# A change to a kernel

A Trainium2 kernel in raw Bass for eight cores. Each change is traced through the code before it is run; then its result is given, and at the end why.

## The inputs

From the reference program:

~~~python
D_MODEL = 1024
BATCH = 8
SEQ = 2048
DEPTH = 1
CHUNK = 64
Q_BLOCK = 128
HEAD_DIM = 64
N_HEADS_DIFF = D_MODEL // 256
DIFF_V_DIM = 2 * HEAD_DIM
N_HEADS_CHUNK = D_MODEL // 128
LEFT_CHUNKS = 8
BAND = (LEFT_CHUNKS + 1) * CHUNK
REL_CLIP = 128
N_MEM = 256
N_HEADS_MEM = 4
MEM_HEAD_DIM = D_MODEL // N_HEADS_MEM
D_FF = 4 * D_MODEL
ROPE_THETA = 10000.0
LN_EPS = 1e-5
NEG_INF = -1e30
DEEPNORM_ALPHA = (2.0 * DEPTH) ** 0.25
DEEPNORM_BETA = (8.0 * DEPTH) ** -0.25
W_DIFF_QK = N_HEADS_DIFF * 2 * HEAD_DIM
W_DIFF_V = N_HEADS_DIFF * DIFF_V_DIM
W_CHUNK = N_HEADS_CHUNK * HEAD_DIM
MIX_WIDTH = W_DIFF_V + W_CHUNK
IN_SPLITS = [W_DIFF_QK, W_DIFF_QK, W_DIFF_V, W_CHUNK, W_CHUNK, W_CHUNK]
IN_WIDTH = sum(IN_SPLITS)
def setup_inputs(seed: int = 0) -> dict:
    key = jax.random.key(seed)
    ks = jax.random.split(key, 24)
    f32 = jnp.float32
    beta = DEEPNORM_BETA
    x = jax.random.normal(ks[0], (BATCH, SEQ, D_MODEL), f32)
    mem = jax.random.normal(ks[1], (BATCH, N_MEM, D_MODEL), f32)
    start = jax.random.randint(ks[2], (BATCH, 1), 0, 64, dtype=jnp.int32) * CHUNK
    positions = (start + jnp.arange(SEQ, dtype=jnp.int32)[None, :]).astype(jnp.int32)
    col_scale = jnp.concatenate([
        jnp.ones((2 * W_DIFF_QK,), f32), jnp.full((W_DIFF_V,), beta, f32),
        jnp.ones((2 * W_CHUNK,), f32), jnp.full((W_CHUNK,), beta, f32)])
    w_in = jax.random.normal(ks[3], (DEPTH, D_MODEL, IN_WIDTH), f32) * (D_MODEL ** -0.5) * col_scale
    diff_lambda = jax.random.normal(ks[4], (DEPTH, 4, HEAD_DIM), f32) * 0.1
    subln_g = 1.0 + 0.02 * jax.random.normal(ks[5], (DEPTH, DIFF_V_DIM), f32)
    rel_bias = 0.2 * jax.random.normal(ks[6], (DEPTH, N_HEADS_CHUNK, 2 * REL_CLIP + 1), f32)
    w_o = jax.random.normal(ks[7], (DEPTH, MIX_WIDTH, D_MODEL), f32) * (MIX_WIDTH ** -0.5) * beta
    ln1_g = 1.0 + 0.02 * jax.random.normal(ks[8], (DEPTH, D_MODEL), f32)
    ln1_b = 0.02 * jax.random.normal(ks[9], (DEPTH, D_MODEL), f32)
    w_mq = jax.random.normal(ks[10], (DEPTH, D_MODEL, D_MODEL), f32) * (D_MODEL ** -0.5)
    w_mk = jax.random.normal(ks[11], (DEPTH, D_MODEL, D_MODEL), f32) * (D_MODEL ** -0.5)
    w_mv = jax.random.normal(ks[12], (DEPTH, D_MODEL, D_MODEL), f32) * (D_MODEL ** -0.5) * beta
    w_mo = jax.random.normal(ks[13], (DEPTH, D_MODEL, D_MODEL), f32) * (D_MODEL ** -0.5) * beta
    ln2_g = 1.0 + 0.02 * jax.random.normal(ks[14], (DEPTH, D_MODEL), f32)
    ln2_b = 0.02 * jax.random.normal(ks[15], (DEPTH, D_MODEL), f32)
    w_up = jax.random.normal(ks[16], (DEPTH, D_MODEL, D_FF), f32) * (D_MODEL ** -0.5) * beta
    w_down = jax.random.normal(ks[17], (DEPTH, D_FF, D_MODEL), f32) * (D_FF ** -0.5) * beta
    ln3_g = 1.0 + 0.02 * jax.random.normal(ks[18], (DEPTH, D_MODEL), f32)
    ln3_b = 0.02 * jax.random.normal(ks[19], (DEPTH, D_MODEL), f32)
    return {"x": x, "mem": mem, "positions": positions, "w_in": w_in,
            "diff_lambda": diff_lambda, "subln_g": subln_g, "rel_bias": rel_bias,
            "w_o": w_o, "ln1_g": ln1_g, "ln1_b": ln1_b,
            "w_mq": w_mq, "w_mk": w_mk, "w_mv": w_mv, "w_mo": w_mo,
            "ln2_g": ln2_g, "ln2_b": ln2_b, "w_up": w_up, "w_down": w_down,
            "ln3_g": ln3_g, "ln3_b": ln3_b}
~~~

## The kernel

This version passes the check below. Parts that the changes do not touch are left out, as marked.

~~~python
import math
from contextlib import ExitStack
import numpy as np
import ml_dtypes
import concourse.bass as bass
import concourse.mybir as mybir
from concourse.bass_utils import run_bass_kernel_spmd
F32 = mybir.dt.float32
BF16 = mybir.dt.bfloat16
I32 = mybir.dt.int32
AF = mybir.ActivationFunctionType
ALU = mybir.AluOpType
S_LEN = 2048
D = 1024
NT = 16
NG = 4
KC = 8
ALPHA = 2.0 ** 0.25
LAMBDA_INIT = 0.8 - 0.6 * math.exp(0.0)
LN_EPS = 1e-5
MASK_NEG = -1.0e4
CW1 = 6.28125
CW2 = 2.0 * math.pi - 6.28125
TWO_PI = 2.0 * math.pi
ARENA_BYTES = 210944
DIFF_UNITS = [("d", g, h, i) for g in range(8) for h in range(4) for i in range(g + 1)]
def chunk_kts(G):
    return list(range(max(0, 4 * G - 4), 4 * G + 4))
def chunk_geom(G, kt):
    q0 = G * 512
    return max(0, q0 - 128 * kt), min(640, q0 + 512 - 128 * kt)
CHUNK_UNITS = [("c", G, hp, kt) for G in range(NG) for hp in range(4) for kt in chunk_kts(G)]
ATT = DIFF_UNITS + CHUNK_UNITS
N_DIFF = len(DIFF_UNITS)
ROPE = [(4 * half + c, G) for G in range(NG) for half in range(2) for c in range(4)]
BIASED = [m for m in range(N_DIFF, len(ATT)) if chunk_geom(ATT[m][1], ATT[m][3])[0] < 256]
def group_of(m):
    return ("do",) + ATT[m][1:3] if m < N_DIFF else ("co",) + ATT[m][1:3]
def opens(m):
    return m == 0 or group_of(m - 1) != group_of(m)
def closes(m):
    return m == len(ATT) - 1 or group_of(m + 1) != group_of(m)
def projection_order():
    o = [("ang",), ("wld", 0)] + [("xld", t) for t in range(4)] + [("wld", 1)]
    o += [("xld", t) for t in range(4, 8)] + [("wld", 2)]
    def tokens(G):
        first = [("xtr", 4 * G), ("xtr", 4 * G + 1), ("va", 4 * G), ("xtr", 4 * G + 2), ("va", 4 * G + 1),
                 ("xtr", 4 * G + 3), ("va", 4 * G + 2), ("va", 4 * G + 3)]
        return first + ([("xld", t) for t in range(4 * G + 8, 4 * G + 12)] if G < 2 else [])
    turned = []
    def heads(half, G, extra=()):
        extra = list(extra)
        out = []
        for c in range(4 * half, 4 * half + 4):
            out.append(("qk", c, G))
            if turned:
                out.append(("rot",) + turned[-1])
            turned.append((c, G))
            if extra:
                out.append(extra.pop(0))
        return out
    def later(G):
        return [("xtr", t) for t in range(4 * G, 4 * G + 4)], [("va", t) for t in range(4 * G, 4 * G + 4)]
    o += tokens(0)[:4] + [("sin",)] + tokens(0)[4:] + heads(0, 0) + [("lam",)] + tokens(1) + heads(1, 0)
    tr, va = later(2)
    o += heads(0, 1, tr) + va + heads(1, 1)
    tr, va = later(3)
    o += heads(0, 2, tr) + va + heads(1, 2) + heads(0, 3) + heads(1, 3)
    return o + [("vb", 0), ("rot",) + turned[-1], ("vb", 1), ("vb", 2)]
def fill_order():
    f = [(("vb", t), 1.72, 0) for t in range(3, NT)]
    for c in range(8, 16):
        f += [(("qk", c, G), 1.72, 0) for G in range(NG)]
    f += [(("mtr", mt), 0.45, 0) for mt in range(2)]
    f += [(("km", i), 1.76, 0) for i in range(4)] + [(("vt", i), 1.76, 0) for i in range(4)]
    for h in range(4):
        f += [(("wqt", 2 * h + i), 0.45, 0) for i in range(2)] + [(("kp", h, i), 0.44, 0) for i in range(4)]
    f += [(("vp", half, h, mt), 0.44, 0) for half in range(2) for h in range(4) for mt in range(2)]
    for G in range(2):
        behind = max(m for m in range(N_DIFF, len(ATT)) if ATT[m][1] == G) + 5
        f += [(("wo", t), 3.5, behind) for t in range(4 * G, 4 * G + 4)]
        if G == 0:
            f += [(("ln", 0, 0), 0.0, 0)] + [(("af", 0, t), 0.0, 0) for t in range(4)]
    return f
def attention_order():
    def scalar_us(m):
        if m < N_DIFF:
            return 0.75 if ATT[m][1] == ATT[m][3] else 0.98
        j0, j1 = chunk_geom(ATT[m][1], ATT[m][3])
        return 0.2 + 0.00167 * (j1 - j0) + (1.2 if closes(m) else 0.0)
    fill = fill_order()
    rate = sum(f[1] for f in fill) / sum(scalar_us(m) for m in range(len(ATT)))
    o = [("A", 0), ("A", 1)]
    owed = 0.0
    heads = 45
    for m in range(len(ATT)):
        while fill and fill[0][2] <= m and owed > (0.3 if opens(m) else 1.5) * fill[0][1]:
            unit, us, _ = fill.pop(0)
            o.append(unit)
            owed -= us
            heads -= 1
        o.append(("V", m))
        owed += rate * scalar_us(m)
        if m == 96:
            o.append(("bt",))
        if closes(m):
            n = [k for k in range(m + 1) if closes(k)]
            done = len(n)
            g, h = (done - 1) // 4, (done - 1) % 4
            if 1 <= g <= 8 and h < 3:
                o.append((("rs", "nm", "dt")[h], g - 1))
        if m + 2 == N_DIFF:
            while heads > 0:
                unit, us, _ = fill.pop(0)
                o.append(unit)
                owed -= us
                heads -= 1
        if m + 2 < len(ATT):
            o.append(("A", m + 2))
    return o + [f[0] for f in fill]
def cross_order():
    o = []
    def normal(ln, G):
        return [("ln", ln, G)] + [("af", ln, t) for t in range(4 * G, 4 * G + 4)]
    def scores(G, extra):
        s = [("S", G, 0), ("S", G, 1), ("z", G, 0), ("S", G, 2), ("z", G, 1), ("S", G, 3), ("z", G, 2)]
        return s + extra[:1] + [("z", G, 3)] + extra[1:]
    def turn(ln, G):
        return [("tr", ln, G, half) for half in range(2)]
    def values(G):
        return [("vo", t) for t in range(4 * G, 4 * G + 4)]
    wo = [("wo", t) for t in range(NT)]
    o += turn(0, 0) + normal(0, 1) + scores(0, wo[8:11]) + values(0) + normal(1, 0)
    o += turn(0, 1) + scores(1, wo[11:12] + normal(0, 2) + wo[12:14]) + values(1) + turn(1, 0) + normal(1, 1)
    o += turn(0, 2) + scores(2, wo[14:16] + normal(0, 3)) + values(2) + turn(1, 1) + normal(1, 2)
    o += turn(0, 3) + scores(3, turn(1, 2)) + values(3) + normal(1, 3)
    o += [("up", 0, G, j) for G in range(2) for j in range(4)] + turn(1, 3)
    return o
def mlp_order():
    o = [("up", 0, G, j) for G in (2, 3) for j in range(4)] + [("dn", 0, t) for t in range(NT)]
# ... lines 141 to 154 left out
ORDER = projection_order() + [("att",)] + attention_order() + [("pairs",)] + cross_order() + mlp_order()
BANK_OF = {f"b{i}": (i,) for i in range(8)}
BANK_OF.update({f"p{i}": (2 * i, 2 * i + 1) for i in range(4)})
def psum_plan():
    plan, before = {}, {}
# ... lines 160 to 162 left out
    def take(key, slot):
        used[slot] += 1
        plan[key] = (slot, used[slot])
        before[key] = sorted({holder[b] for b in BANK_OF[slot] if b in holder})
        for b in BANK_OF[slot]:
            holder[b] = (slot, used[slot])
    phase = "singles"
    for it in ORDER:
# ... lines 171 to 179 left out
        elif k in ("xtr", "va", "vb", "qk", "rot", "dt", "mtr", "km", "vt", "wqt", "kp", "vp", "wo", "tr", "S", "z", "vo",
                   "up", "dn"):
# ... lines 182 to 216 left out
def build_program():
    nc = bass.Bass("TRN2", target_bir_lowering=False)
    def din(name, shape, dt=F32):
        return nc.dram_tensor(name, list(shape), dt, kind="ExternalInput").ap()
# ... lines 221 to 239 left out
    out_d = nc.dram_tensor("out", [S_LEN, D], F32, kind="ExternalOutput").ap()
    plan, before = psum_plan()
    slot_of, turn_of_piece, opening, freed = weight_tables()
    with ExitStack() as st:
        AR = st.enter_context(nc.sbuf_tensor("arena", [128, ARENA_BYTES // 4], F32))
        PSALL = st.enter_context(nc.psum_tensor("psall", [128, 8 * 512], F32))
        PS = [PSALL[:, i * 512:(i + 1) * 512] for i in range(8)]
        def pspair(b0):
            return PSALL[:, b0 * 512:(b0 + 2) * 512].rearrange("p (t n) -> p t n", t=2)
        def sem(name):
            return st.enter_context(nc.semaphore(name))
        top = [0]
        def f32(n):
            a = (top[0] + 31) // 32 * 32
            top[0] = a + 4 * n
            assert top[0] <= ARENA_BYTES, top[0]
            return AR[:, a // 4:a // 4 + n]
        def bf16(n):
            return f32(n // 2).bitcast(BF16)
        def at(offset):
            top[0] = offset
        cf = f32(8)
        cb = bf16(256)
        ones_bf = bf16(128)
        smallf = f32(16)
        lnt = f32(32)
        st6 = f32(24).rearrange("p (r a b) -> p r a b", r=2, a=2)
# ... lines 267 to 277 left out
        XT = bf16(KC * S_LEN).rearrange("p (c t) -> p c t", c=KC)
        m_qk = top[0]
        at(m_xt)
        KP = bf16(8 * D).rearrange("p (c n) -> p c n", c=8)
        VP = bf16(8 * D).rearrange("p (c n) -> p c n", c=8)
        at(m_xt)
        HID = [bf16(8 * 512).rearrange("p (c t) -> p c t", c=8) for _ in range(NG)]
        at(m_qk)
        QKT = bf16(16 * S_LEN).rearrange("p (c t) -> p c t", c=16)
        m_va = top[0]
        def YC(c, a, b):
            return QKT[:, c if c < 4 else c + 4, a:b]
        VA = bf16(NT * 4 * 130).rearrange("p (t h e) -> p t h e", t=NT, h=4)
        m_vb = top[0]
        VB = bf16(NT * 512).rearrange("p (t n) -> p t n", t=NT)
# ... lines 293 to 296 left out
        PX = bf16(8 * 512).rearrange("p (c t) -> p c t", c=8)
# ... lines 298 to 305 left out
        q16 = [bf16(512) for _ in range(2)]
# ... lines 307 to 316 left out
        BT = bt_flat.rearrange("p (h j) -> p h j", h=8)
# ... lines 318 to 329 left out
        MB = bf16(2 * D).rearrange("p (t n) -> p t n", t=2)
        MEMT = bf16(KC * 256).rearrange("p (c t) -> p c t", c=KC)
        KT = bf16(KC * 256).rearrange("p (c t) -> p c t", c=KC)
        VT = bf16(KC * 256).rearrange("p (c t) -> p c t", c=KC)
        at(m_sp)
        WQT = [[bf16(1024) for _ in range(2)] for _ in range(2)]
# ... lines 336 to 349 left out
        GB = [GB0, GB1, GB2]
        X = []
# ... lines 352 to 354 left out
        def xgroup(G):
            at((m_qk + 4 * 4096, m_va, m_epi, m_qk + 12 * 4096)[G])
            return f32(4 * D).rearrange("p (t n) -> p t n", t=4)
# ... lines 358 to 371 left out
        s_q16 = sem("q16")
        s_rope = sem("rope_done")
        s_btin, s_btcin, s_lamin, s_gin = sem("bt_in"), sem("btc_in"), sem("lam_in"), sem("g_in")
        s_bt = sem("bt_ready")
        s_le, s_lx = sem("lam_sums"), sem("lam_exps")
        s_msk = sem("diff_masked")
        s_ss = sem("diff_sums")
# ... lines 379 to 402 left out
        def wcols(k):
            return ring[slot_of[k]].rearrange("p (k n) -> p k n", k=8)
        def wrows(k):
            return ring[slot_of[k]].rearrange("p (k n) -> p k n", k=4)
        emptied_by = {}
        for n, it in enumerate([u for u in ORDER if u[0] in ("vb", "qk") and (u[0] == "vb" or u[1] >= 8)]):
            emptied_by[it] = "act" if n % 3 == 2 else "dve"
        for n, it in enumerate([u for u in ORDER if u[0] in ("mtr", "km", "vt", "wqt", "kp", "vp")]):
            emptied_by[it] = "act" if n % 2 else "dve"
        square_of = {}
        for it in ORDER:
# ... lines 414 to 417 left out
        def ready(e, key):
            s, u = plan[key]
            e.wait_ge(full[s], u)
            return BANK_OF[s][0]
        def emptied(e, *keys):
            need = {}
            for key in keys:
                s, u = plan[key]
                need[s] = max(u, need.get(s, 0))
            for s in sorted(need):
                e.wait_ge(free[s], need[s])
# ... lines 429 to 435 left out
            e.dma_start(out=gbc, in_=subg_d).then_inc(s_gin, 16)
            e.dma_start(out=lnt, in_=lnt_d).then_inc(s_lnt, 16)
            e.wait_ge(s_sin, 3)
            for g in range(NG):
                rows, cs = slice(32 * g, 32 * g + 32), slice(g * 512, (g + 1) * 512)
                for r in range(4):
                    out = slice(32 * r, 32 * r + 32)
                    e.dma_start(out=cos_t[out, cs], in_=ang_c[rows, :]).then_inc(s_cos_t[g], 16)
                    e.dma_start(out=sin_t[out, cs], in_=(ang_s if r % 2 else ang_p)[rows, :]).then_inc(s_sin_t[g], 16)
            e.wait_ge(s_rope, 32)
            e.dma_start(out=BT, in_=bt_d.rearrange("h p j -> p h j")).then_inc(s_btin, 16)
            e.dma_start(out=btc_all, in_=btc_d).then_inc(s_btcin, 16)
            def load_x(G):
                src = x_d[G * 512:(G + 1) * 512, :].rearrange("(t p) n -> p t n", p=128)
                e.dma_start(out=xgroup(G), in_=src).then_inc(s_x[G], 16)
            ready(e, ("A", N_DIFF - 1))
            load_x(0)
            ready(e, ("do", 7, 3))
            load_x(1)
            ready(e, ("dt", 7))
            load_x(2)
            ready(e, ("vp", 1, 3, 0))
            ready(e, ("vp", 1, 3, 1))
            e.dma_start(out=GB[0], in_=lnp_d[0].rearrange("a p n -> p a n")).then_inc(s_gb[0], 16)
            ready(e, ("A", len(ATT) - 1))
            load_x(3)
            emptied(e, ("co", 3, 3))
            e.dma_start(out=GB[1], in_=lnp_d[1].rearrange("a p n -> p a n")).then_inc(s_gb[1], 16)
            ready(e, ("tr", 1, 3, 1))
            e.dma_start(out=GB[2], in_=lnp_d[2].rearrange("a p n -> p a n")).then_inc(s_gb[2], 16)
            for t in range(NT):
                e.wait_ge(s_aff[2], t + 1)
                e.dma_start(out=out_d[t * 128:(t + 1) * 128, :], in_=X[t]).then_inc(s_out[t], 16)
            for t in range(NT):
                e.wait_ge(s_out[t], 16)
        @block.gpsimd
        def _(e):
            order = [0]
            def step(i):
                i.then_inc(s_pl, 1)
                order[0] += 1
            def ordered():
                e.wait_ge(s_pl, order[0])
            def piece(k):
                if k >= 3:
                    ready(e, freed[k])
                kind, w_d, off = pieces[k]
                if kind == "c":
                    dst, src = wcols(k), w_d[:, off:off + 512]
                else:
                    dst, src = wrows(k), w_d[off:off + 512, :]
                e.dma_start(out=dst, in_=src.rearrange("(k p) n -> p k n", p=128)).then_inc(s_w[slot_of[k]], 16)
            def affine(ln, t):
                e.wait_ge(s_xn[ln], t + 1)
                step(e.tensor_scalar(X[t], X[t], mv[:, ln, t, 0:1], rstd[:, ln, t:t + 1], ALU.subtract, ALU.mult))
                if t == 0:
                    e.wait_ge(s_gb[ln], 16)
                ordered()
                step(e.tensor_tensor(X[t], X[t], GB[ln][:, 0, :], ALU.mult))
                ordered()
                e.tensor_tensor(X[t], X[t], GB[ln][:, 1, :], ALU.add).then_inc(s_aff[ln], 1)
            for it in ORDER:
                k = it[0]
                if k == "xld":
                    t = it[1]
                    if t >= 8:
                        ready(e, ("xtr", t - 8))
                    e.dma_start(out=xb[t % 8], in_=x_d[t * 128:(t + 1) * 128, :]).then_inc(s_xb[t % 8], 16)
                elif k == "wld":
                    piece(it[1])
                elif k == "rot":
                    n = ROPE.index(it[1:])
                    c, G = it[1:]
                    emptied(e, ("qk", c, G), it)
                    e.tensor_tensor(QKT[:, c, G * 512:(G + 1) * 512], scr[2 * (n % 2)], scr[2 * (n % 2) + 1],
                                    ALU.add).then_inc(s_rope, 1)
                elif k == "lam":
                    e.wait_ge(s_le, 2)
                    e.dma_start(out=MB, in_=mem_d.rearrange("(t p) n -> p t n", p=128)).then_inc(s_mem, 16)
                elif k == "af":
                    affine(it[1], it[2])
                elif k == "g3":
                    t = it[1]
                    if t % 2 == 1:
                        e.wait_ge(s_xn[2], t + 1)
                        if t == 1:
                            e.wait_ge(s_gb[2], 16)
                        e.tensor_tensor(X[t], X[t], GB[2][:, 0, :], ALU.mult).then_inc(s_gamp, 1)
                        e.wait_ge(s_gamp, (t + 1) // 2)
                    else:
                        e.wait_ge(s_gam, t // 2 + 1)
                        if t == 0:
                            e.wait_ge(s_gb[2], 16)
                    e.tensor_tensor(X[t], X[t], GB[2][:, 1, :], ALU.add).then_inc(s_aff[2], 1)
                for q in range(3, 32):
                    if freed[q] == it:
                        piece(q)
        @block.tensor
        def _(e):
            def claim(key):
                for s, u in before[key]:
                    e.wait_ge(free[s], u)
                return BANK_OF[plan[key][0]][0]
            def done(i, key):
                i.then_inc(full[plan[key][0]], 1)
            def chain(out, pairs):
                for n, (lhs, rhs) in enumerate(pairs):
                    i = e.matmul(out, lhs, rhs, start=n == 0, stop=n == len(pairs) - 1)
                return i
            def transposes(b, srcs):
                pb = PS[b][:].bitcast(BF16)
                for n, src in enumerate(srcs):
                    i = e.transpose(pb[:, n * 128:(n + 1) * 128], src, ident)
                return i
            def token_major(it, w, t):
                b = claim(it)
                done(chain(PS[b], [(XT[:, k, t * 128:(t + 1) * 128], w[:, k, :]) for k in range(KC)]), it)
            e.wait_ge(s_cb, 16)
            for it in ORDER:
                k = it[0]
                for q in range(32):
                    if opening[q] == it:
                        e.wait_ge(s_w[slot_of[q]], 16 * turn_of_piece[q])
                if k == "xtr":
                    t = it[1]
                    e.wait_ge(s_xb[t % 8], 16 * (t // 8 + 1))
                    b = claim(it)
                    done(transposes(b, [xb[t % 8][:, c * 128:(c + 1) * 128] for c in range(KC)]), it)
                elif k == "va":
                    emptied(e, ("xtr", it[1]))
                    token_major(it, wcols(0), it[1])
                elif k == "vb":
                    token_major(it, wcols(3), it[1])
                elif k == "qk":
                    c, G = it[1:]
                    w = wcols({0: 1, 1: 2, 2: 4, 3: 5}[c // 4])
                    b = claim(it)
                    if c == 0:
                        emptied(e, *[("xtr", t) for t in range(4 * G, 4 * G + 4)])
                    cs = slice((c % 4) * 128, (c % 4 + 1) * 128)
                    done(chain(PS[b], [(w[:, q, cs], XT[:, q, G * 512:(G + 1) * 512]) for q in range(KC)]), it)
                elif k == "rot":
                    n = ROPE.index(it[1:])
                    b = claim(it)
                    e.wait_ge(s_q16, n + 1)
                    done(e.matmul(PS[b], perm, q16[n % 2], start=True, stop=True), it)
                elif k == "A":
                    m = it[1]
                    kind, g, h, i = ATT[m]
                    if m == 0:
                        e.wait_ge(s_rope, 32)
                        e.wait_ge(s_ones, 2)
                    if m == N_DIFF:
# ... lines 589 to 685 left out
                elif k == "wo":
                    t = it[1]
                    G = t // 4
# ... lines 689 to 704 left out
                            j = e.transpose(pb[:, o:o + 128], xn[ln][i][:, f * 128:(f + 1) * 128], ident)
                    done(j, it)
                elif k == "S":
                    G, h = it[1:]
                    if h == 0:
                        emptied(e, ("tr", 0, G, 0), ("tr", 0, G, 1))
                        if G == 0:
                            emptied(e, *[u for u in ORDER if u[0] == "kp"])
                    b = claim(it)
                    for mt in range(2):
                        o = h * 256 + mt * 128
                        j = chain(PS[b + mt], [(KP[:, f, o:o + 128], YC(f, G * 512, (G + 1) * 512)) for f in range(8)])
                    done(j, it)
                elif k == "z":
                    G, h = it[1:]
                    b = claim(it)
                    emptied(e, ("S", G, h))
                    done(chain(PS[b], [(ones_bf, PX[:, 2 * h + mt, :]) for mt in range(2)]), it)
                elif k == "vo":
                    t = it[1]
                    G = t // 4
                    if t % 4 == 0:
                        emptied(e, *[("z", G, h) for h in range(4)])
                        if G == 0:
                            emptied(e, *[u for u in ORDER if u[0] == "vp"])
                    b = claim(it)
                    ts = slice((t % 4) * 128, (t % 4 + 1) * 128)
                    for half in range(2):
                        j = chain(PS[b + half], [(PX[:, c, ts], VP[:, c, half * 512:(half + 1) * 512]) for c in range(8)])
                    done(j, it)
                elif k == "up":
                    p, G, jj = it[1:]
                    w = wcols(16 + 4 * p + jj // 2)
                    if p == 0 and jj == 0:
                        emptied(e, ("tr", 1, G, 0), ("tr", 1, G, 1))
                    b = claim(it)
                    for q in range(2):
                        fc = 2 * (jj % 2) + q
                        j = chain(PS[b + q], [(w[:, f, fc * 128:(fc + 1) * 128], YC(f, G * 512, (G + 1) * 512)) for f in range(8)])
                    done(j, it)
                elif k == "dn":
                    p, t = it[1:]
                    e.wait_ge(s_sq, square_of["up", p, t // 4, 3])
                    b = claim(it)
                    ts = slice((t % 4) * 128, (t % 4 + 1) * 128)
                    for half in range(2):
                        hs = slice(half * 512, (half + 1) * 512)
                        j = chain(PS[b + half], [(HID[t // 4][:, f, ts], wrows(18 + 4 * p + f // 4)[:, f % 4, hs])
                                                 for f in range(8)])
                    done(j, it)
        @block.scalar
        def _(e):
            order = [0]
            def step(i):
                i.then_inc(s_ac, 1)
                order[0] += 1
            def ordered():
                e.wait_ge(s_ac, order[0])
            def empties(i, key):
                i.then_inc(free[plan[key][0]], 1)
            e.wait_ge(s_cf, 16)
            for it in ORDER:
                k = it[0]
                if k == "xtr":
                    t = it[1]
                    b = ready(e, it)
                    empties(e.copy(XT[:, :, t * 128:(t + 1) * 128],
                                   PS[b][:].bitcast(BF16).rearrange("p (c t) -> p c t", c=KC)), it)
                elif k == "va":
                    b = ready(e, it)
                    empties(e.copy(VA[:, it[1], :, 0:128], PS[b][:].rearrange("p (h e) -> p h e", h=4)), it)
                elif k == "sin":
                    e.wait_ge(s_tab, 1)
                    e.activation(ang_c, ang_c, AF.Sin).then_inc(s_sin, 1)
                    e.activation(ang_p, ang_s, AF.Sin, scale=-1.0).then_inc(s_sin, 1)
                    e.activation(ang_s, ang_s, AF.Sin).then_inc(s_sin, 1)
                elif k == "qk" and it[1] < 8:
                    n = ROPE.index(it[1:])
                    b = ready(e, it)
                    e.copy(q16[n % 2], PS[b]).then_inc(s_q16, 1)
                elif k == "lam":
                    e.wait_ge(s_le, 2)
                    e.activation(smallf[:, 1:2], smallf[:, 1:2], AF.Exp).then_inc(s_lx, 1)
                    e.activation(smallf[:, 2:3], smallf[:, 2:3], AF.Exp).then_inc(s_lx, 1)
                elif emptied_by.get(it) == "act":
                    b = ready(e, it)
                    if k == "vb":
                        i = e.copy(VB[:, it[1], :], PS[b])
                    elif k == "qk":
                        i = e.copy(QKT[:, it[1], it[2] * 512:(it[2] + 1) * 512], PS[b])
                    elif k == "mtr":
                        i = e.copy(MEMT[:, :, it[1] * 128:(it[1] + 1) * 128],
                                   PS[b][:].bitcast(BF16).rearrange("p (c t) -> p c t", c=KC))
                    elif k in ("km", "vt"):
                        dst = KT if k == "km" else VT
                        i = e.copy(dst[:, 2 * it[1]:2 * it[1] + 2, :], PS[b][:].rearrange("p (c t) -> p c t", c=2))
                    elif k == "wqt":
                        i = e.copy(WQT[it[1] // 2 % 2][it[1] % 2], PS[b][:].bitcast(BF16))
                    elif k == "kp":
                        h, f = it[1:]
                        i = e.copy(KP[:, 2 * f:2 * f + 2, h * 256:(h + 1) * 256], PS[b][:].rearrange("p (c t) -> p c t", c=2))
                    else:
                        half, h, mt = it[1:]
                        i = e.copy(VP[:, 2 * h + mt, half * 512:(half + 1) * 512], PS[b])
                    empties(i, it)
                elif k == "A":
                    m = it[1]
                    b = ready(e, it)
                    p = ptp[m % 3]
                    if m < N_DIFF:
                        w = 384 if ATT[m][1] == ATT[m][3] else 512
                        empties(e.activation(p[:, :, 0:w], pspair(b)[:, :, 0:w], AF.Exp, scale=0.125), it)
                    else:
                        j0, j1 = chunk_geom(ATT[m][1], ATT[m][3])
                        w, plain = j1 - j0, min(j1, 576) - j0
                        if m in BIASED:
                            e.wait_ge(s_bias, BIASED.index(m) + 1)
                        i = e.activation(p[:, :, 0:plain], pspair(b)[:, :, 0:plain], AF.Exp, scale=0.125)
                        if plain < w:
                            i = e.activation(p[:, :, plain:w], pspair(b)[:, :, plain:w], AF.Exp, scale=0.125, bias=maskb2)
                        empties(i, it)
                elif k == "V" and it[1] >= N_DIFF and closes(it[1]):
                    ready(e, group_of(it[1]))
                    step(e.activation(rzc, PS[5], AF.Ln))
                    ordered()
                    e.activation(rzc, rzc, AF.Exp, scale=-1.0).then_inc(s_crz, 1)
                elif k == "rs":
                    g = it[1]
                    e.wait_ge(s_ss, g + 1)
                    step(e.activation(rsd[g % 2], ssd[g % 2], AF.Ln, scale=1.0 / 128.0, bias=epsc))
                    ordered()
                    e.activation(rsd[g % 2], rsd[g % 2], AF.Exp, scale=-0.5).then_inc(s_rs, 1)
                elif k == "ln":
                    ln, G = it[1:]
                    e.wait_ge(s_mv[ln], 4 * (G + 1))
                    r4 = rstd[:, ln, 4 * G:4 * G + 4]
                    step(e.activation(r4, mv[:, ln, 4 * G:4 * G + 4, 1], AF.Ln, bias=epsc))
                    ordered()
                    e.activation(r4, r4, AF.Exp, scale=-0.5).then_inc(s_rstd[ln], 1)
                    e.wait_ge(s_rstd[ln], G + 1)
                    e.wait_ge(s_nmr[ln], G + 1)
                    if G:
                        ready(e, ("tr", ln, G - 1, 1))
                    for i in range(4):
                        t = 4 * G + i
                        e.activation(xn[ln][i], X[t], AF.Identity, scale=rstd[:, ln, t:t + 1],
                                     bias=nmr[:, ln, t:t + 1]).then_inc(s_xn[ln], 1)
                elif k == "tr" and it[3] == 0:
                    ln, G, half = it[1:]
                    b = ready(e, it)
                    if ln == 0 and G == 0:
                        e.wait_ge(s_lnt, 16)
                    for c in range(4):
                        f = 4 * half + c
                        pb = PS[b + c // 2][:].bitcast(BF16)
                        i = e.activation(YC(f, G * 512, (G + 1) * 512), pb[:, (c % 2) * 512:(c % 2 + 1) * 512], AF.Identity,
                                         scale=lnt[:, 16 * ln + f:16 * ln + f + 1],
                                         bias=lnt[:, 16 * ln + 8 + f:16 * ln + 8 + f + 1])
                    empties(i, it)
                elif k == "S":
                    G, h = it[1:]
                    b = ready(e, it)
                    empties(e.activation(PX[:, 2 * h:2 * h + 2, :], pspair(b), AF.Exp, scale=1.0 / 16.0), it)
                elif k == "z":
                    b = ready(e, it)
                    step(e.activation(PS[b], PS[b], AF.Ln))
                    ordered()
                    e.activation(PS[b], PS[b], AF.Exp, scale=-1.0).then_inc(s_rz, 1)
                elif k == "up":
                    n = square_of[it]
# ... lines 875 to 878 left out
                elif k == "l3":
# ... lines 880 to 883 left out
                    ordered()
                    step(e.activation(r1, r1, AF.Exp, scale=-0.5))
                    ordered()
                    step(e.activation(n1, n1, AF.Identity, scale=r1))
# ... lines 888 to 890 left out
        def _(e):
            order = [0]
            def step(i):
                i.then_inc(s_dv, 1)
                order[0] += 1
            def ordered():
                e.wait_ge(s_dv, order[0])
            def empties(i, key):
                i.then_inc(free[plan[key][0]], 1)
            neglam, e1, e2 = smallf[:, 0:1], smallf[:, 1:2], smallf[:, 2:3]
            ov = pspair(4)
            rz = rzd[:, 0:4].rearrange("p (t q) -> p t q", t=2)
# ... lines 903 to 910 left out
                step(e.tensor_copy(ang_p, posi))
                ordered()
                step(e.tensor_scalar(ang_k, ang_p, invf_lo, None, ALU.mult))
                ordered()
                step(e.scalar_tensor_tensor(sa, ang_p, invf, ang_k, ALU.mult, ALU.add))
                ordered()
                step(e.tensor_scalar(ang_k, sa, 1.0 / TWO_PI, None, ALU.mult))
                ordered()
                step(e.tensor_copy(ki, ang_k))
                ordered()
                step(e.tensor_copy(ang_k, ki))
                ordered()
                step(e.scalar_tensor_tensor(sa, ang_k, -CW1, sa, ALU.mult, ALU.add))
                ordered()
                step(e.scalar_tensor_tensor(sa, ang_k, -CW2, sa, ALU.mult, ALU.add))
                ordered()
                step(e.tensor_scalar(ang_k, sa, math.pi, -TWO_PI, ALU.is_gt, ALU.mult))
                ordered()
                step(e.tensor_tensor(sa, sa, ang_k, ALU.add))
                ordered()
                step(e.tensor_scalar(ang_k, sa, -math.pi, TWO_PI, ALU.is_lt, ALU.mult))
                ordered()
                step(e.tensor_tensor(sa, sa, ang_k, ALU.add))
                ordered()
                step(e.tensor_scalar(ca, sa, math.pi / 2, None, ALU.add))
                ordered()
                step(e.tensor_scalar(ang_k, ca, math.pi, -TWO_PI, ALU.is_gt, ALU.mult))
                ordered()
                e.tensor_tensor(ca, ca, ang_k, ALU.add).then_inc(s_tab, 1)
                e.wait_ge(s_tab, 1)
            def diff_combine(g, h):
                b = ready(e, ("do", g, h))
                y = yb[g % 2]
                ordered()
                step(e.reciprocal(rz, ov[:, :, 0:258].rearrange("p t (q e) -> p t q e", q=2)[:, :, :, 128]))
                ordered()
                step(e.tensor_scalar(rzn, rz[:, 1, :], neglam, None, ALU.mult))
                for q in range(2):
                    step(e.tensor_scalar(y[:, q, h, :], ov[:, 0, q * 129:q * 129 + 128], rz[:, 0, q:q + 1], None, ALU.mult))
                ordered()
                for q in range(2):
                    i = e.scalar_tensor_tensor(y[:, q, h, :], ov[:, 1, q * 129:q * 129 + 128], rzn[:, q:q + 1],
                                               y[:, q, h, :], ALU.mult, ALU.add)
                    if q == 0:
                        step(i)
                empties(i, ("do", g, h))
            def stats(ln, t):
                s = st6[:, t % 2, :, :]
                ordered()
                step(e.bn_stats(s[:, 0, :], X[t][:, 0:512]))
                step(e.bn_stats(s[:, 1, :], X[t][:, 512:1024]))
                ordered()
                i = e.bn_aggr(mv[:, ln, t, :], s)
                if ln < 2:
                    i.then_inc(s_mv[ln], 1)
                else:
                    step(i)
                    ordered()
                    e.tensor_scalar(nmr[:, 2, t:t + 1], mv[:, 2, t, 0:1], -1.0, None, ALU.mult).then_inc(s_mv[2], 1)
            for it in ORDER:
                k = it[0]
                if k == "ang":
                    angles()
                elif k == "rot":
                    c, G = it[1:]
                    n = ROPE.index(it[1:])
                    cs = slice(G * 512, (G + 1) * 512)
                    b = ready(e, ("qk", c, G))
                    e.wait_ge(s_q16, n + 1)
                    e.wait_ge(s_cos_t[G], 64)
                    e.wait_ge(s_sin_t[G], 64)
                    if n >= 2:
                        e.wait_ge(s_rope, n - 1)
                    empties(e.tensor_tensor(scr[2 * (n % 2)], PS[b], cos_t[:, cs], ALU.mult), ("qk", c, G))
                    b = ready(e, it)
                    empties(e.tensor_tensor(scr[2 * (n % 2) + 1], PS[b], sin_t[:, cs], ALU.mult), it)
                elif k == "lam":
                    e.wait_ge(s_lamin, 16)
                    lp2 = lp.rearrange("p (a d) -> p a d", a=2)
                    l4 = lamt.rearrange("p (a d) -> p a d", a=4)
                    step(e.tensor_tensor(lp2[:, 0, :], l4[:, 0, :], l4[:, 1, :], ALU.mult))
                    step(e.tensor_tensor(lp2[:, 1, :], l4[:, 2, :], l4[:, 3, :], ALU.mult))
                    ordered()
                    e.reduce_sum(e1, lp2[:, 0, :], mybir.AxisListType.X).then_inc(s_le, 1)
                    e.reduce_sum(e2, lp2[:, 1, :], mybir.AxisListType.X).then_inc(s_le, 1)
                    e.wait_ge(s_lx, 2)
                    step(e.scalar_tensor_tensor(neglam, e2, -LAMBDA_INIT, e1, ALU.add, ALU.subtract))
                    e.wait_ge(s_gin, 16)
                    step(e.tensor_scalar(gbc, gbc, 1.0 - LAMBDA_INIT, None, ALU.mult))
                elif k == "bt":
                    e.wait_ge(s_btin, 16)
                    e.wait_ge(s_btcin, 16)
                    for h in range(8):
                        step(e.tensor_scalar(BT[:, h, :], BT[:, h, :], btc_all[:, h:h + 1], None, ALU.subtract))
                    ordered()
                    e.tensor_scalar(bt_flat, bt_flat, 8.0, None, ALU.mult).then_inc(s_bt, 1)
                elif emptied_by.get(it) == "dve":
                    b = ready(e, it)
                    if k == "vb":
                        i = e.tensor_copy(VB[:, it[1], :], PS[b])
                    elif k == "qk":
                        i = e.tensor_copy(QKT[:, it[1], it[2] * 512:(it[2] + 1) * 512], PS[b])
                    elif k == "mtr":
                        i = e.tensor_copy(MEMT[:, :, it[1] * 128:(it[1] + 1) * 128],
                                          PS[b][:].bitcast(BF16).rearrange("p (c t) -> p c t", c=KC))
                    elif k in ("km", "vt"):
                        dst = KT if k == "km" else VT
                        i = e.tensor_copy(dst[:, 2 * it[1]:2 * it[1] + 2, :], PS[b][:].rearrange("p (c t) -> p c t", c=2))
                    elif k == "wqt":
                        i = e.tensor_copy(WQT[it[1] // 2 % 2][it[1] % 2], PS[b][:].bitcast(BF16))
                    elif k == "kp":
                        h, f = it[1:]
                        i = e.tensor_copy(KP[:, 2 * f:2 * f + 2, h * 256:(h + 1) * 256],
                                          PS[b][:].rearrange("p (c t) -> p c t", c=2))
                    else:
                        half, h, mt = it[1:]
                        i = e.tensor_copy(VP[:, 2 * h + mt, half * 512:(half + 1) * 512], PS[b])
                    empties(i, it)
                elif k == "A":
                    m = it[1]
                    if m in BIASED:
                        _, G, hp, kt = ATT[m]
                        j0, j1 = chunk_geom(G, kt)
                        wa = min(j1, 256) - j0
                        b = ready(e, it)
                        if m == BIASED[0]:
                            e.wait_ge(s_bt, 1)
                        pp = pspair(b)[:, :, 0:wa]
                        e.tensor_tensor(pp, pp, BT[:, 2 * hp:2 * hp + 2, j0:j0 + wa], ALU.add).then_inc(s_bias, 1)
                elif k == "V" and it[1] < N_DIFF:
                    m = it[1]
                    _, g, h, i = ATT[m]
                    if i == g:
                        emptied(e, ("A", m))
                        p32 = ptp[m % 3][64:128, :, :].bitcast(F32).rearrange("p t (k n) -> p t k n", k=2)
                        e.memset(p32[:, :, :, 0:32], 0.0).then_inc(s_msk, 1)
                        diff_combine(g, h)
                        if h == 3:
                            emptied(e, ("do", g, 3))
                            yf = yb[g % 2].rearrange("p q h e -> p (q h e)")
                            ordered()
                            step(e.tensor_tensor(ysq, yf, yf, ALU.mult))
                            ordered()
                            e.reduce_sum(ssd[g % 2], ysq.rearrange("p (x e) -> p x e", x=8),
                                         mybir.AxisListType.X).then_inc(s_ss, 1)
                            e.wait_ge(s_ss, g + 1)
                elif k == "V" and closes(it[1]):
                    _, G, hp, _ = ATT[it[1]]
                    key = group_of(it[1])
                    ready(e, key)
                    e.wait_ge(s_crz, scored.index(it[1]) + 1)
                    empties(e.tensor_tensor(QKT[:, 8 + hp, G * 512:(G + 1) * 512], PS[4], rzc, ALU.mult), key)
                elif k == "nm":
                    g = it[1]
                    e.wait_ge(s_rs, g + 1)
                    if g >= 2:
                        ready(e, ("dt", g - 2))
                    ordered()
                    for q in range(2):
                        for h in range(4):
                            i = e.scalar_tensor_tensor(y16[g % 2][:, q, h, :], yb[g % 2][:, q, h, :],
                                                       rsd[g % 2][:, 4 * q + h:4 * q + h + 1], gbc, ALU.mult, ALU.mult)
# ... lines 1073 to 1199 left out
_CACHE = {}
def kernel(**inputs):
    in_maps = _prep(**inputs)
    if "nc" not in _CACHE:
        _CACHE["nc"] = build_program()
    res = run_bass_kernel_spmd(_CACHE["nc"], in_maps, core_ids=list(range(8)))
    return np.stack([r["out"] for r in res.results], axis=0).astype(np.float32)
~~~

## The check

Each version is built for the chip and then run in the instruction-level simulator with its race detector on. The run must end, and the outputs must be finite and agree with the reference within bounds. A version can fail by a data race, a semaphore race, a deadlock, NaN or inf, wrong values, a read of memory that it has not written, or a refusal by the build. The simulator fills memory that was never written with NaN and refuses most reads of bytes that still belong to an earlier tile.

## Change 1, to the kernel above

~~~diff
--- before.py
+++ after.py
@@ -41,7 +41,7 @@
 def closes(m):
     return m == len(ATT) - 1 or group_of(m + 1) != group_of(m)
 def projection_order():
-    o = [("ang",), ("wld", 0)] + [("xld", t) for t in range(4)] + [("wld", 1)]
+    o = [("ang",), ("lam", 0), ("wld", 0)] + [("xld", t) for t in range(4)] + [("wld", 1)]
     o += [("xld", t) for t in range(4, 8)] + [("wld", 2)]
     def tokens(G):
         first = [("xtr", 4 * G), ("xtr", 4 * G + 1), ("va", 4 * G), ("xtr", 4 * G + 2), ("va", 4 * G + 1),
@@ -61,7 +61,7 @@
         return out
     def later(G):
         return [("xtr", t) for t in range(4 * G, 4 * G + 4)], [("va", t) for t in range(4 * G, 4 * G + 4)]
-    o += tokens(0)[:4] + [("sin",)] + tokens(0)[4:] + heads(0, 0) + [("lam",)] + tokens(1) + heads(1, 0)
+    o += tokens(0)[:4] + [("sin",)] + tokens(0)[4:] + heads(0, 0) + [("lam", 1)] + tokens(1) + heads(1, 0)
     tr, va = later(2)
     o += heads(0, 1, tr) + va + heads(1, 1)
     tr, va = later(3)
@@ -509,7 +509,7 @@
                     emptied(e, ("qk", c, G), it)
                     e.tensor_tensor(QKT[:, c, G * 512:(G + 1) * 512], scr[2 * (n % 2)], scr[2 * (n % 2) + 1],
                                     ALU.add).then_inc(s_rope, 1)
-                elif k == "lam":
+                elif it == ("lam", 1):
                     e.wait_ge(s_le, 2)
                     e.dma_start(out=MB, in_=mem_d.rearrange("(t p) n -> p t n", p=128)).then_inc(s_mem, 16)
                 elif k == "af":
@@ -778,14 +778,13 @@
                     e.activation(ang_c, ang_c, AF.Sin).then_inc(s_sin, 1)
                     e.activation(ang_p, ang_s, AF.Sin, scale=-1.0).then_inc(s_sin, 1)
                     e.activation(ang_s, ang_s, AF.Sin).then_inc(s_sin, 1)
-                elif k == "qk" and it[1] < 8:
-                    n = ROPE.index(it[1:])
-                    b = ready(e, it)
-                    e.copy(q16[n % 2], PS[b]).then_inc(s_q16, 1)
-                elif k == "lam":
                     e.wait_ge(s_le, 2)
                     e.activation(smallf[:, 1:2], smallf[:, 1:2], AF.Exp).then_inc(s_lx, 1)
                     e.activation(smallf[:, 2:3], smallf[:, 2:3], AF.Exp).then_inc(s_lx, 1)
+                elif k == "qk" and it[1] < 8:
+                    n = ROPE.index(it[1:])
+                    b = ready(e, it)
+                    e.copy(q16[n % 2], PS[b]).then_inc(s_q16, 1)
                 elif emptied_by.get(it) == "act":
                     b = ready(e, it)
                     if k == "vb":
@@ -984,7 +983,7 @@
                     empties(e.tensor_tensor(scr[2 * (n % 2)], PS[b], cos_t[:, cs], ALU.mult), ("qk", c, G))
                     b = ready(e, it)
                     empties(e.tensor_tensor(scr[2 * (n % 2) + 1], PS[b], sin_t[:, cs], ALU.mult), it)
-                elif k == "lam":
+                elif it == ("lam", 0):
                     e.wait_ge(s_lamin, 16)
                     lp2 = lp.rearrange("p (a d) -> p a d", a=2)
                     l4 = lamt.rearrange("p (a d) -> p a d", a=4)
@@ -993,6 +992,7 @@
                     ordered()
                     e.reduce_sum(e1, lp2[:, 0, :], mybir.AxisListType.X).then_inc(s_le, 1)
                     e.reduce_sum(e2, lp2[:, 1, :], mybir.AxisListType.X).then_inc(s_le, 1)
+                elif it == ("lam", 1):
                     e.wait_ge(s_lx, 2)
                     step(e.scalar_tensor_tensor(neglam, e2, -LAMBDA_INIT, e1, ALU.add, ALU.subtract))
                     e.wait_ge(s_gin, 16)
~~~

### Trace

1. The diff, hunk by hunk.
 - `projection_order`, first line: adds `("lam", 0)` after `("ang",)`.
 - `projection_order`, later line: `("lam",)` becomes `("lam", 1)` in the same place.
 - GpSimd: the MB load now matches `it == ("lam", 1)`; it waits on `s_le` and increments `s_mem`.
 - ScalarE: the two Exp on `smallf[:, 1:2]` and `[:, 2:3]`, with the `s_le` wait and `s_lx` increments, move to the end of the `sin` branch. The `qk` branch keeps its text.
 - VectorE, two hunks: products and sums run at `("lam", 0)`; the `s_lx` wait, `neglam` and the `gbc` scaling run at `("lam", 1)`. Buffers: `lamt`, `lp`, `smallf` columns 0 to 2, `gbc`.

2. Does every engine match the new tuples correctly? On ScalarE neither lam tuple meets a printed branch: `k == "qk" and it[1] < 8` fails on its first half, and `emptied_by` holds only vb, qk, mtr, km, vt, wqt, kp and vp. On TensorE no printed branch names lam. On GpSimd `("lam", 0)` meets nothing, and `freed[q] == it` compares with keys that `ready` looks up in `plan`, so they are PSUM keys. The printed list of PSUM kinds has no lam; parts of `psum_plan` and `weight_tables` are left out. Dispatch closes there.

3. Can the earlier waits form a cycle? VectorE runs `angles()`, ending with `then_inc(s_tab, 1)` and `e.wait_ge(s_tab, 1)`, then `("lam", 0)`, which waits `s_lamin` 16. The load of `lamt` lies in left-out lines; the printed sync lines around `gbc` and `lnt` come before `e.wait_ge(s_sin, 3)`, and no printed sync line after it loads `lamt`. ScalarE reaches `sin` after xtr 0, xtr 1, va 0 and xtr 2. None of those needs VectorE in the printed lines. It waits `s_tab` 1, runs three Sins (`s_sin` reaches 3), then waits `s_le` 2. VectorE gives both increments without waiting on ScalarE. The Sins precede the new wait, so the table DMAs are released either way. No cycle appears.

4. First VectorE trip in `("lam", 0)`: two `tensor_tensor` steps write the halves of `lp`, `ordered()` waits for the full `s_dv` count, then `reduce_sum` writes e1 and e2 with `s_le` 1 and 2. ScalarE reads both only at `s_le` 2 and writes the Exps in place, `s_lx` 1 and 2. VectorE next touches e1 and e2 at `("lam", 1)`, after `e.wait_ge(s_lx, 2)`. `neglam` is (e2 − LAMBDA_INIT) − e1, with both exponentials done. Read and write order is carried by semaphores throughout; each semaphore still has two increments and a target of 2.

5. Could the earlier write of `lp` strike bytes still in use? Its address is left out. Angle scratch used by VectorE alone is finished at `s_tab`. Sharing with `ang_c`, `ang_s` or `ang_p` would have been unordered before too: the old place followed rot 2 of G = 0, which waits only `s_cos_t[0]` and `s_sin_t[0]`, while DMAs for g = 1 to 3 still read those tables. Beyond the MB load's wait on `s_le`, taken in step 6, the printed lines give no sign of sharing with another buffer.

6. Does the MB load lose an ordering, now that `s_le` reaches 2 early? Before lam, `heads(0, 0)` gives qk 0, qk 1, rot 0, qk 2, rot 1, qk 3, rot 2. GpSimd at rot 2 runs `emptied(e, ("qk", c, G), it)`, met by VectorE's two products for that rotation. So GpSimd is already behind all VectorE work up to rot 2, plus `s_le` 2 for the reads of `lamt` and `lp`. That is the reach the old increment had; the middle trips rot 0 and rot 1 are covered likewise.

7. Later consumers: `neglam` and `gbc` remain counted steps, and `diff_combine` and `nm` call `ordered()` before reading them. The `s_gin` wait stays beside the `gbc` write. The operands are unchanged [P, 1] and SBUF views. The Trainium skill's ScalarE page says loads are placed before any activation that needs another table set, so Exp following Sin changes cost rather than value.

8. Weighing: the riskiest new access is ScalarE's in-place Exp inside `sin`, closed by `e.wait_ge(s_le, 2)` before it and `e.wait_ge(s_lx, 2)` before `neglam`. The remaining doubt is the unprinted placement of `lp` and `lamt`. The forecast is a pass.

Verdict before the run: it passes the check (chance of passing: 92 in 100).

### Result

The version passed the check. It also gave the right result on a Trainium2 chip.

## Why change 1 passed

A near version failed with a data race:

~~~text
RaceCondition: Single-core race (core 0)
READ(arena) without proper synchronization with prior op WRITE(arena) which is Activation instruction #13, but this READ is only synchronized with Activation instructions through #9.
Prior Instruction I-8667 : ACT Activation out=[dt.float32@arena_set+201:[[52736, 128], [1, 1]]] in=[dt.float32@arena_set+201:[[52736, 128], [1, 1]], 0, 1, 0] func=ActivationFunctionType.Exp  update:S[lam_exps]++1
Current Instruction I-8672 : ACT Activation out=[dt.float32@arena_set+201:[[52736, 128], [1, 1]]] in=[dt.float32@arena_set+201:[[52736, 128], [1, 1]], 0, 1, 0] func=ActivationFunctionType.Exp  update:S[lam_exps]++1
~~~

From that version to this one:

~~~diff
--- before.py
+++ after.py
@@ -779,11 +779,11 @@
                     e.activation(ang_p, ang_s, AF.Sin, scale=-1.0).then_inc(s_sin, 1)
                     e.activation(ang_s, ang_s, AF.Sin).then_inc(s_sin, 1)
-                elif k == "qk" and it[1] < 8:
-                    n = ROPE.index(it[1:])
-                    b = ready(e, it)
-                    e.copy(q16[n % 2], PS[b]).then_inc(s_q16, 1)
                     e.wait_ge(s_le, 2)
                     e.activation(smallf[:, 1:2], smallf[:, 1:2], AF.Exp).then_inc(s_lx, 1)
                     e.activation(smallf[:, 2:3], smallf[:, 2:3], AF.Exp).then_inc(s_lx, 1)
+                elif k == "qk" and it[1] < 8:
+                    n = ROPE.index(it[1:])
+                    b = ready(e, it)
+                    e.copy(q16[n % 2], PS[b]).then_inc(s_q16, 1)
                 elif emptied_by.get(it) == "act":
                     b = ready(e, it)
~~~

The riskiest point is where the two in-place `AF.Exp` on `smallf[:, 1:2]` and `smallf[:, 2:3]` sit. In this version they end the `sin` branch, and `("sin",)` occurs once in `ORDER`, so each column is exponentiated once. `e.wait_ge(s_le, 2)` orders them after both `reduce_sum`; `e.wait_ge(s_lx, 2)` in `("lam", 1)` holds `neglam` until both are done, because exactly two increments exist. No cycle arises: VectorE gives `s_tab` and `s_le` without waiting on ScalarE.

In the near version the same three lines stood at the end of `elif k == "qk" and it[1] < 8:`. That branch runs for c 0 to 7 and G 0 to 3, 32 times, so the Exps repeat. The message names this: instruction I-8672 reads the column that I-8667 wrote, both Activation Exp updating `lam_exps`, same address. From the second trip `s_le` is already 2, so the wait passes at once, and no wait on `s_lx` stands between the two writes on ScalarE. The detector ordered the reader only through instruction #9, the writer being #13. Moving the lines above the `qk` test removes the repetition. The rule, that queue order alone does not order a read after a write, comes from the message; the skill's VectorE page states a like hazard for that engine.

The trace in hindsight. The forecast was right. Steps 3 and 4 decided it: one `sin` trip, `s_le` 2 before the Exps, `s_lx` 2 before `neglam`. Step 4's two increments of `s_lx` rest on `sin` being a single item, which the trace did not say outright; the near version failed on just that count. Steps 3 and 5 rested on left-out lines for the load of `lamt` and the placement of `lp`; the pass in the simulator and the right result on the chip show no failure from either. The table-load remark in step 7 agrees with the ScalarE page.

To carry over. When a block that updates a buffer in place moves into another branch of an item loop, count how often that branch runs, and check that the increments still total what the waiter expects and that no repeat reads its own earlier write without a wait.
